# A change to a kernel

A Trainium2 kernel in raw Bass. Each change is traced through the code before it is run; then its result is given, and at the end why.

## The inputs

From the reference program:

~~~python
D_MODEL = 1024
BATCH = 1
SEQ = 256
DEPTH = 2
GRID_W = 64
CTX_LEN = 256
EPS = 1e-6
ROPE_BASE = 10000.0
ATTN_BLOCK = 128
A_HEADS = 4
A_DK = 128
A_DV = 128
A_WIDTH = A_HEADS * A_DK
HGRN_CHUNK = 16
B_HEADS = 4
B_HALF = 64
B_DV = 2 * B_HALF
B_WIDTH = B_HEADS * B_DV
EVEN_IN = 5 * A_WIDTH + 3 * B_WIDTH
C_HEADS = 16
C_KV_HEADS = 4
C_HEAD_DIM = 64
C_WINDOW = 128
ODD_IN = (C_HEADS + 2 * C_KV_HEADS) * C_HEAD_DIM
N_EXPERTS = 16
N_GROUPS = 4
EXPERTS_PER_GROUP = N_EXPERTS // N_GROUPS
TOP_K = 2
D_EXPERT = 1024
MOE_BLOCK = 128
N_EVEN = (DEPTH + 1) // 2
N_ODD = DEPTH // 2
F32 = jnp.float32
DEPTH_2 = 1
F_GROUP_W = 128
F_WIDTH = D_MODEL // 2
F_GROUPS = F_WIDTH // F_GROUP_W
D_INNER = (3 * D_MODEL) // 2
SSD_HEAD_DIM = 64
SSD_HEADS = D_INNER // SSD_HEAD_DIM
SSD_GROUPS = 4
D_STATE = 128
CONV_W = 3
CHUNK = 128
CONV_CH = D_INNER + 2 * SSD_GROUPS * D_STATE
N_BRANCH = 2
P_IN = F_WIDTH + D_INNER + CONV_CH + 2 * SSD_HEADS + N_BRANCH * D_MODEL
EC_FACTOR = 2
def setup_inputs(seed=0):
    out = dict(first_inputs(seed))
    for name, value in second_inputs(seed + 1).items():
        if name != "x":
            out[name + "_2"] = value
    return out
def setup_inputs(seed=0):
    import zlib
    import numpy as np
    out = dict(_drawn_inputs(seed))
    spreads = {}
    factors = {'hgrn_lb_logits': 3.872,
     'hgrn_onorm_g': 3.215,
     'swa_sink': 8.0,
     'norm_ffn_post_2': 4.029,
     'd_skip_2': 2.953}
    for name, (base, spread) in spreads.items():
        noise = np.random.default_rng([zlib.crc32(name.encode()), seed]).standard_normal(out[name].shape)
        drawn = base * np.exp(spread * noise) if base else spread * noise
        out[name] = __import__('jax').numpy.asarray(drawn.astype(out[name].dtype))
    for name, factor in factors.items():
        out[name] = (out[name] * factor).astype(out[name].dtype)
    return out
~~~

## The kernel

This version passes the check below. Parts that the changes do not touch are left out, as marked.

~~~python
import math
import numpy as np
import concourse.bass as bass
from concourse import mybir
P = 128
D = 1024
NS = 5
SLOT = 8 * 512
F32 = mybir.dt.float32
U32 = mybir.dt.uint32
I32 = mybir.dt.int32
F32R = mybir.dt.float32r
ALU = mybir.AluOpType
ACT = mybir.ActivationFunctionType
AX = mybir.AxisListType
# ... lines 16 to 18 left out
C_ID, C_LE, C_LT, C_GE, C_COS, C_SIN, C_ROT, C_NF, C_NB = 0, 128, 256, 384, 512, 768, 1024, 1152, 1280
# ... lines 20 to 76 left out
        self.sem, self.base, self.step = sem, base, step
    def __call__(self, n):
        return self.sem, self.base + self.step * (n + 1)
class Signals:
    def __init__(self, nc):
        self.nc, self.idle, self.made = nc, {}, 0
    def new(self, name, by, step=1):
        idle = self.idle.setdefault(by, [])
        if idle:
            sem, base = idle.pop(0)
        else:
            self.made += 1
            sem, base = self.nc.alloc_semaphore(f"{name}_{self.made}"), 0
        sig = Sig(sem, base, step)
        sig.by = by
        return sig
    def retire(self, total, *sigs):
        for s in sigs:
            self.idle[s.by].append((s.sem, s.base + s.step * total))
class Steps:
    def __init__(self, eng, sem):
        self.eng, self.sem, self.n = eng, sem, 0
    def add(self, ins):
        ins.then_inc(self.sem, 1)
        self.n += 1
# ... lines 102 to 107 left out
class Pieces:
# ... lines 109 to 111 left out
    def add(self, key, src, by, k=8, width=512):
        self.at[key] = len(self.rows)
        self.rows.append((src, by, k, width))
        self.order.append(self.count[by])
        self.count[by] += 1
    def place(self, slots, start, end, extra=(), once=(), first=0):
# ... lines 118 to 135 left out
def program(nc, I, out):
    pe, dve, act, pool, sp = nc.tensor, nc.vector, nc.scalar, nc.gpsimd, nc.sync
    S = Signals(nc)
    vs = Steps(dve, nc.alloc_semaphore("vector_step"))
    gs = Steps(pool, nc.alloc_semaphore("gpsimd_step"))
    met = {e: Steps(e, nc.alloc_semaphore(f"{n}_met")) for e, n in ((pe, "tensor"), (dve, "vector"), (act, "scalar"))}
# ... lines 142 to 161 left out
    X = fixed("X", 4 * D).rearrange("p (c d) -> p c d", c=4)
    MOD = fixed("MOD", D, parts=12)
    KC = fixed("KC", C_KEEP + 7)[:, 0:C_KEEP]
# ... lines 165 to 174 left out
    ident = KC[:, C_ID:C_ID + P]
    PS = nc.alloc_psum_tensor("PS", [P, 4096], F32)[:, :]
    def bank(i, n=1):
        return PS[:, i * 512:(i + n) * 512]
    def room(name, words, at, dt=F32, parts=P):
        assert at + words <= ROOM, (name, at + words)
        return tile(name, words, A0 + at, dt, parts)
# ... lines 182 to 192 left out
    def mm(o, l, r, start, stop, **kw):
        return pe.matmul(o, l, r, start=start, stop=stop, **kw)
# ... lines 195 to 258 left out
    W.place(range(NS), end0, end1, extra=(5, 6, 7), first=end0 + 2 * NS)
    W.place(range(NS), end1, end2, extra=(8, 9), once=(9,), first=moe2 + NS)
# ... lines 261 to 303 left out
    class Cut:
# ... lines 305 to 314 left out
        def scalar(self, i):
# ... lines 316 to 321 left out
            act.copy(self.bufs[i % len(self.bufs)][0], w).then_inc(self.high.sem, 1)
# ... lines 323 to 329 left out
        def tensor_T(self, i, outs, parts, q):
            h, l = (two(a) for a in self.bufs[i % len(self.bufs)])
            xh, xl = parts
            pe.wait_ge(*self.low(self.first + i))
            for j, o in enumerate(outs):
                sl = slice(j * P, (j + 1) * P)
                for c in range(2):
                    k = 2 * q + c
                    mm(o, h[:, c, sl], xh[:, k, :], k == 0, False)
                    mm(o, h[:, c, sl], xl[:, k, :], False, False)
                    last = mm(o, l[:, c, sl], xh[:, k, :], False, k == 7)
            last.then_inc(self.done.sem, 1)
        def tensor(self, i, outs, parts, q, first, last):
            h, l = (two(a) for a in self.bufs[i % len(self.bufs)])
            pe.wait_ge(*self.low(self.first + i))
            for o, (th, tl) in zip(outs, parts):
# ... lines 346 to 351 left out
        def tensor_row(self, i, outs, parts, k):
            h, l = (two(a) for a in self.bufs[i % len(self.bufs)])
            xh, xl = (a[:, k, :] for a in parts)
            pe.wait_ge(*self.low(self.first + i))
            for j, o in enumerate(outs):
                mm(o, xh, h[:, j, :], k == 0, False)
                mm(o, xh, l[:, j, :], False, False)
            for j, o in enumerate(outs):
                end = mm(o, xl, h[:, j, :], False, k == 7)
            end.then_inc(self.done.sem, 1)
    def two(a):
        return a.rearrange("p (c t) -> p c t", c=2)
    def of_chunk(parts, c):
        return tuple((lambda k, a=a: a[:, k, c * P:(c + 1) * P]) for a in parts)
    def normed(chunks, shift, scale, U, HT, rs, squares, there=(), mod_there=()):
# ... lines 367 to 370 left out
        squared, rooted, odd = S.new("squared", "act"), S.new("rooted", "act"), S.new("odd_turned", "act")
# ... lines 372 to 374 left out
        turned = S.new("turned", "pe")
# ... lines 376 to 381 left out
        class stage:
            def scalar():
                if squares is not None:
                    for s in there:
                        act.wait_ge(*s)
                    for i, c in enumerate(chunks):
                        if i:
                            act.wait_ge(*squared(i - 1))
                        act.activation(squares, X[:, c, :], ACT.Square, accum_out=rs[:, i:i + 1]).then_inc(squared.sem, 1)
# ... lines 391 to 393 left out
                for i in range(1, n, 2):
                    act.mul(U[:, chunks[i], :], X[:, chunks[i], :], rs[:, i:i + 1]).then_inc(odd_made.sem, 1)
                act.wait_ge(*mod_kept(0))
                for t in range(1, nb, 2):
                    act.wait_ge(*turned(t))
                    for dst, src, by, plus in of_bank(t):
                        ins = act.activation(dst, src, ACT.Identity, bias=plus, scale=by)
                    ins.then_inc(odd.sem, 1)
            def vector_mean():
# ... lines 403 to 407 left out
                dve.tensor_scalar(rs[:, 0:n], rs[:, 0:n], 1.0 / D, EPS, ALU.mult, ALU.add).then_inc(meant.sem, 1)
# ... lines 409 to 411 left out
            def vector_rows():
# ... lines 413 to 415 left out
                for i in range(0, n, 2):
                    dve.tensor_scalar(U[:, chunks[i], :], X[:, chunks[i], :], rs[:, i:i + 1], None, ALU.mult).then_inc(even_made.sem, 1)
            def vector_out():
                dve.wait_ge(*mod_kept(0))
                for t in range(0, nb, 2):
                    dve.wait_ge(*turned(t))
# ... lines 422 to 429 left out
            def tensor_mod():
                for s in mod_there:
                    pe.wait_ge(*s)
                for k in range(8):
                    last = pe.transpose(bank(7)[:, 12 * k:12 * k + 12], MOD[:, k * P:(k + 1) * P], ident[0:12, 0:12])
                last.then_inc(mod_turned.sem, 1)
            def tensor_turn(banks):
                for t in banks:
# ... lines 438 to 443 left out
                    for j in range(2):
                        k = 2 * (t % 4) + j
                        for c in range(2):
                            last = pe.transpose(bank(t)[:, 256 * j + c * P:256 * j + (c + 1) * P],
                                                U[:, 2 * r + c, k * P:(k + 1) * P], ident)
                    last.then_inc(turned.sem, 1)
# ... lines 450 to 452 left out
            ready = (even(nb // 2 - 1), odd(nb // 2 - 1))
# ... lines 454 to 456 left out
        S.retire(nb // 2, odd, even)
        S.retire(nb, turned)
        return stage
    small_top = [0]
    def small(n):
        small_top[0] += n
        return column(small_top[0] - n, n)
    def to_row(src):
        return src.rearrange("(a b) -> a b", a=1)
    def to_all(src, n):
# ... lines 467 to 473 stand in the diff
            ("ada0", 0, I["ada_b"][0], ((2, I["norm_mix_g"][0]), (8, I["norm_ffn_g"][0])), M0, range(2, 6)),
            ("ada1", 0, I["ada_b"][1], ((2, I["norm_mix_g"][1]), (8, I["norm_ffn_g"][1])), M1, range(6)),
            ("ada2", 1, I["b_mod_2"][0], ((2, I["norm_mix_pre_2"][0]), (4, I["norm_mix_post_2"][0]),
                                          (8, I["norm_ffn_pre_2"][0]), (10, I["norm_ffn_post_2"][0])), M2, range(6))):
        for h in range(2):
            MODS.append((tag, half, bias, gains, dst, js, h))
    mod_loads = [0]
    for m in MODS:
        mod_loads.append(mod_loads[-1] + 1 + 2 * len(m[3]))
    mod_set = S.new("mod_ones", "pool")
    mod_in = S.new("mod_in", "pool_q", 16)
    mod_taken, mod_done = S.new("mod_taken", "dve"), S.new("mod_done", "dve")
# ... lines 486 to 498 stand in the diff
        pool.memset(GB, 1.0).then_inc(mod_set.sem, 1)
        pool.wait_ge(*mod_set(u))
        pool.dma_start(br, bias.rearrange("(a b) -> a b", b=D)[:, sl]).then_inc(mod_in.sem, 16)
        for row, g in gains:
            for r in range(2):
                pool.dma_start(GB[row + r:row + r + 1, :], to_row(g)[:, sl]).then_inc(mod_in.sem, 16)
    def mod_tensor(u):
        tag, half, _, _, _, js, h = MODS[u]
        sums, _, br = mod_tiles(u)
        for j in js:
            w, n = piece((tag, j, h))
            pe.wait_ge(*landed(n))
            if j == js[0] and u:
                pe.wait_ge(*mod_taken(u - 1))
            for c in range(8):
                q = c % 4
                last = mm(bank(6)[32 * q:32 * q + 32, :], CP[:, half, c, 10 - 2 * j:42 - 2 * j], w[:, c, :],
                          j == js[0] and c < 4, j == js[-1] and c > 3, skip_group_check=True)
            last.then_inc(used.sem, 1)
            yield
        pe.wait_ge(*mod_taken(u))
        pe.wait_ge(*mod_in(mod_loads[u + 1] - 1))
        if u:
            pe.wait_ge(*mod_done(u - 1))
        mm(bank(7)[0:12, :], KC[:, C_SUM:C_SUM + 12], sums, True, False)
        mm(bank(7)[0:12, :], KC[0:6, C_REP:C_REP + 12], br, False, True).then_inc(mod_summed.sem, 1)
        yield
    def mod_vector(u):
        tag, _, _, _, dst, js, h = MODS[u]
        sums, GB, _ = mod_tiles(u)
        for _ in js:
            yield
        dve.wait_ge(*consumed(W.at[tag, js[-1], h]))
        dve.tensor_copy(sums, bank(6)).then_inc(mod_taken.sem, 1)
        o = MOD[:, 512 * h:512 * h + 512] if dst is None else GB
        dve.wait_ge(*mod_summed(u))
        dve.scalar_tensor_tensor(out=o, in0=bank(7)[0:12, :], scalar=KC[0:12, C_ONE:C_ONE + 1], in1=GB,
                                 op0=ALU.add, op1=ALU.mult).then_inc(mod_done.sem, 1)
        yield
    def mod_scalar(u):
        _, _, _, _, dst, js, h = MODS[u]
        _, GB, _ = mod_tiles(u)
# ... lines 541 to 543 left out
        act.dma_start(dst[:, 512 * h:512 * h + 512], GB).then_inc(mod_out.sem, 16)
        yield
    def all_of(g):
        for _ in g:
            pass
    def in_turns(*parts):
        parts = list(parts)
        while parts:
            for g in list(parts):
                for _ in g:
                    break
# ... lines 555 to 561 stand in the diff
        for n, name in enumerate(("c", "c_ctx", "c_2", "c_ctx_2")):
            v = I[name] if name in ("c_ctx", "c_ctx_2") else I[name][0]
            sp.dma_start(c_rows[8 * n:8 * n + 8, :], v.rearrange("(a b) -> a b", b=P)).then_inc(c_in.sem, 16)
        sp.dma_start(KC, I["consts"][:, 0:C_KEEP]).then_inc(consts_in.sem, 16)
        sp.dma_start(X[:, 0:2, :], I["x"][0].rearrange("(c p) d -> p c d", p=P)).then_inc(x_in.sem, 16)
        sp.dma_start(X[:, 2:4, :], I["ctx"][0].rearrange("(c p) d -> p c d", p=P)).then_inc(x_in.sem, 16)
        sync_pieces(0, end0)
    def front_tensor():
        pe.wait_ge(*c_in(3))
        pe.wait_ge(*consts_in(0))
        pe.transpose(bank(7)[:, 0:32], c_rows, ident[0:32, 0:32]).then_inc(c_turned.sem, 1)
# ... lines 573 to 600 left out
    H = chunked(room("H", 4 * D, 0), 4)
# ... lines 602 to 610 left out
    part_tiles = [room("parts", 4096, 9984 + 4096 * i, F32R) for i in range(2)]
# ... lines 612 to 614 left out
    Q, FF, FB = (fm(room(n, 2048, 2048 * i)) for i, n in enumerate(("Q", "FF", "FB")))
# ... lines 616 to 618 left out
    lbr, on, lg, lb, oml, t8 = small(128), small(128), small(24), small(8), small(8), small(8)
    keep_small = small_top[0]
    ht_out = S.new("ht_out", "act_q", 16)
    lv_in, lbr_in, on_in = (S.new(n, "pool_q", 16) for n in ("levels_in", "bounds_in", "onorm_in"))
# ... lines 623 to 632 left out
    def part_scalar(HT, HP, q):
        sl = slice(2 * q, 2 * q + 2)
        act.copy(HP[0][:, sl, :], HT[:, sl, :]).then_inc(part_high.sem, 1)
    def part_vector(HT, HP, q):
        sl = slice(2 * q, 2 * q + 2)
        dve.wait_ge(*part_high(q))
        dve.tensor_tensor(HP[1][:, sl, :], HT[:, sl, :], HP[0][:, sl, :].bitcast(F32), ALU.subtract).then_inc(part_low.sem, 1)
    def project_a_scalar():
# ... lines 641 to 648 left out
        for n in range(3):
# ... lines 650 to 658 left out
            if n == 0:
                act.wait_ge(*lb_taken(1))
                act.activation(lg, lg, ACT.Exp).then_inc(lb_exped.sem, 1)
# ... lines 662 to 695 left out
    def project_a_tensor():
# ... lines 697 to 699 left out
        pe.transpose(bank(7)[:, 0:24], lbr[0:24, :], ident[0:24, 0:24]).then_inc(lb_turned.sem, 1)
# ... lines 701 to 743 left out
    def hgrn_vector(d):
# ... lines 745 to 748 left out
        for step, c in enumerate(chunk_order(d)):
# ... lines 750 to 768 left out
            for i in range(10):
# ... lines 770 to 779 left out
                if 1 <= i < 8:
                    l = i - 1
                    e, w = es[l % 2], ws[l % 2]
                    dve.wait_ge(*R["exped"](7 * step + l))
                    if l > 1:
                        dve.wait_ge(*R["scored"](8 * step + l - 2))
# ... lines 786 to 789 left out
                if 2 <= i:
# ... lines 791 to 794 left out
                    dve.wait_ge(*R["scored"](8 * step + l))
# ... lines 796 to 803 left out
            if step:
                dve.wait_ge(*R["grow_exp"](step - 1))
                dve.wait_ge(*R["scored"](8 * step + 7))
# ... lines 807 to 835 left out
    def hgrn_scalar(d):
# ... lines 837 to 839 left out
        for step, c in enumerate(chunk_order(d)):
# ... lines 841 to 847 left out
            act.activation(et, h4(cum)[:, :, end], ACT.Exp).then_inc(R["end_exp"].sem, 1)
            for i in range(10):
                if i < 7:
# ... lines 851 to 854 left out
                    ins.then_inc(R["exped"].sem, 1)
                yield
            if step:
                act.wait_ge(*R["gathered"](8 * step + 7))
                act.activation(ee, cum, ACT.Exp).then_inc(R["grow_exp"].sem, 1)
# ... lines 860 to 863 left out
            act.activation(ee, ee, ACT.Exp).then_inc(R["left_exp"].sem, 1)
            yield
            act.wait_ge(*R["t_made"](step))
            act.copy(tA, hgrn_bank(d, 11 * step + 9)).then_inc(R["t_taken"].sem, 1)
            yield
    def hgrn_tensor(d):
        kt_, cum, ee, kk, qq, A_, tA, Sf = hgrn_tiles[d]
        S_, R = h4(Sf), recur[d]
        for step, c in enumerate(chunk_order(d)):
# ... lines 873 to 875 left out
            for i in range(10):
                if 1 <= i < 9:
# ... lines 878 to 891 left out
                    last.then_inc(R["scored"].sem, 1)
# ... lines 893 to 948 left out
    def onorm_vector():
# ... lines 950 to 960 left out
        for c in allc:
            for h in range(4):
                sl = slice(h * P, (h + 1) * P)
# ... lines 964 to 1002 left out
    def project_b_scalar():
        for q in range(4):
            act.copy(HP2[0][:, 2 * q:2 * q + 2, :], HT[:, 2 * q:2 * q + 2, :]).then_inc(part_high.sem, 1)
# ... lines 1006 to 1008 left out
        for n in range(4):
            for q in range(4):
                cutB.scalar(4 * n + q + 2)
            if n == 0:
# ... lines 1013 to 1018 left out
                act.activation(l2, l2, ACT.Exp).then_inc(lam_exped.sem, 1)
# ... lines 1020 to 1022 left out
    def project_b_vector():
# ... lines 1024 to 1034 left out
        for n in range(4):
            for q in range(4):
                cutB.vector(4 * n + q + 2)
            if n == 0:
# ... lines 1039 to 1046 left out
                dve.tensor_reduce(l2, two(lt), AX.X, ALU.add).then_inc(lam_summed.sem, 1)
# ... lines 1048 to 1063 left out
    def part_vector2(q):
        sl = slice(2 * q, 2 * q + 2)
        dve.wait_ge(*part_high(q))
        dve.tensor_tensor(HP2[1][:, sl, :], HT[:, sl, :], HP2[0][:, sl, :].bitcast(F32), ALU.subtract).then_inc(part_low.sem, 1)
# ... lines 1068 to 1100 left out
    aT = [room("weights_T", 512, 16128 + 512 * i) for i in range(2)]
# ... lines 1102 to 1104 left out
    scored, maxed = S.new("scored", "pe"), S.new("maxed", "dve")
    exped, mixed = S.new("exped", "act"), S.new("mixed", "dve")
    turned, valued = S.new("turned", "pe"), S.new("valued", "pe")
    even_taken, odd_taken, y_taken = S.new("even_taken", "dve"), S.new("odd_taken", "act"), S.new("y_taken", "dve")
# ... lines 1109 to 1116 left out
    def diff_tensor():
        def scores(u):
            qi, h = divmod(u, 4)
            k0, nk = keys_of(qi)
            if u > 1:
                pe.wait_ge(*exped(u - 2))
            for m in range(2):
                pr = slice(64 * m, 64 * m + 64)
                mm(bank(2 * (u % 2) + m)[:, 0:nk], QA[pr, h, qi * P:(qi + 1) * P], KA[pr, h, k0:k0 + nk],
                   True, True).then_inc(scored.sem, 1)
        def turn(u):
# ... lines 1128 to 1130 left out
            if u > 1:
                pe.wait_ge(*(even_taken, odd_taken)[u % 2](u // 2 - 1))
            for j in range(nk // P):
                last = pe.transpose(b[:, j * P:(j + 1) * P], Pm[0][u % 4][:, j * P:(j + 1) * P], ident)
            last.then_inc(turned.sem, 1)
        def values(u):
            qi, h = divmod(u, 4)
            k0, nk = keys_of(qi)
            pe.wait_ge(*(even_taken, odd_taken)[u % 2](u // 2))
            if h == 0 and qi > 1:
                pe.wait_ge(*y_taken(qi - 2))
# ... lines 1142 to 1144 left out
            last.then_inc(valued.sem, 1)
        staggered(16, scores, None, None, turn, values)
    def diff_scalar():
        def exps(u):
            nk, st = keys_of(u // 4)[1], sts[u % 4]
            act.wait_ge(*maxed(u))
            for m in range(2):
                ins = act.activation(Pm[m][u % 4][:, 0:nk], bank(2 * (u % 2) + m)[:, 0:nk], ACT.Exp,
                                     bias=st[:, m:m + 1], scale=0.125, accum_out=st[:, 2 + m:3 + m])
            ins.then_inc(exped.sem, 1)
        def take(u):
            nk = keys_of(u // 4)[1]
            if u % 2:
                act.wait_ge(*turned(u))
                if u > 1:
                    act.wait_ge(*valued(u - 2))
                act.copy(aT[1][:, 0:nk], bank(5)[:, 0:nk]).then_inc(odd_taken.sem, 1)
# ... lines 1162 to 1164 left out
    def diff_vector():
        def maxima(u):
            nk, st = keys_of(u // 4)[1], sts[u % 4]
            if u > 3:
                dve.wait_ge(*turned(u - 4))
            for m in range(2):
                dve.wait_ge(*scored(2 * u + m))
                vs.add(dve.tensor_reduce(st[:, m:m + 1], bank(2 * (u % 2) + m)[:, 0:nk], AX.X, ALU.max))
            dve.wait_ge(*vs.now)
            dve.tensor_scalar(st[:, 0:2], st[:, 0:2], -0.125, None, ALU.mult).then_inc(maxed.sem, 1)
        def mix(u):
            nk, st = keys_of(u // 4)[1], sts[u % 4]
            a0, a1 = (Pm[m][u % 4][:, 0:nk] for m in range(2))
            dve.wait_ge(*exped(u))
# ... lines 1179 to 1182 left out
        def take(u):
            nk = keys_of(u // 4)[1]
            if u % 2 == 0:
                dve.wait_ge(*turned(u))
                if u > 1:
                    dve.wait_ge(*valued(u - 2))
                dve.tensor_copy(aT[0][:, 0:nk], bank(4)[:, 0:nk]).then_inc(even_taken.sem, 1)
        def keep(u):
            if u % 4 == 3:
                dve.wait_ge(*valued(u))
                dve.tensor_copy(YB[:, u // 4, :], bank(6 + u // 4 % 2)).then_inc(y_taken.sem, 1)
# ... lines 1194 to 1206 left out
        for c in allc:
            for h in range(4):
                sl = slice(h * P, (h + 1) * P)
# ... lines 1210 to 1259 left out
    def wo_vector():
        for t in range(8):
            c, j = t // 2, 4 * (t % 2)
            sl = slice(c * P, (c + 1) * P)
# ... lines 1264 to 1271 left out
        for h in range(2):
            for q in range(4):
                cutW.vector(4 * h + q + 2)
            sl = slice(h * 512, h * 512 + 512)
            dve.wait_ge(*cutW.through(4 * h + 3))
            dve.wait_ge(*gate_taken(1))
            for c in allc:
# ... lines 1279 to 1281 left out
                dve.tensor_tensor(branch[c % 2], bank(k), gate_rows[c // 2][:, sl], ALU.mult).then_inc(added.sem, 1)
                dve.wait_ge(*added(k))
                dve.tensor_tensor(X[:, c, sl], X[:, c, sl], branch[c % 2], ALU.add).then_inc(gained.sem, 1)
# ... lines 1285 to 1294 left out
    def routed(layer, chunks, BL, zeroed, resume):
# ... lines 1296 to 1304 left out
        parts = room("logit_parts", 512, 8192)[:, 0:nch * P]
# ... lines 1306 to 1366 left out
        def route_scalar():
            def rows(ts):
                for t in ts:
                    c, g = divmod(t, 2)
                    act.wait_ge(*row_turned(t))
                    act.copy(H[:, c, 512 * g:512 * g + 512], bank(2 + t % 6)).then_inc(row_made.sem, 1)
# ... lines 1373 to 1381 left out
        def route_vector():
# ... lines 1383 to 1385 left out
            dve.tensor_copy(parts, bank(0)[:, 0:nch * P]).then_inc(parts_kept.sem, 1)
# ... lines 1387 to 1516 left out
        def wide_turn_tensor(B, t, src):
# ... lines 1518 to 1521 left out
            last.then_inc(B.turned.sem, 1)
        def wide_turn_scalar(B, t, dst, j):
            act.wait_ge(*B.turned(t))
            act.copy(dst[0][:, j:j + 4, :], chunked(bank(6 + t % 2), 4)).then_inc(B.high.sem, 1)
# ... lines 1526 to 1570 left out
        def wide_hidden(B, m):
            dve.wait_ge(*B.cut.through(B.first_unit(m, "u") + 7))
            for h in range(2):
                sl = slice(h * 512, h * 512 + 512)
                dve.wait_ge(*B.silu(2 * m + h))
                dve.tensor_tensor(hid[m % 2][:, sl], hid[m % 2][:, sl], bank(2 + h), ALU.mult).then_inc(B.hidden.sem, 1)
        def wide_out_scalar(B, m):
# ... lines 1578 to 1580 left out
            act.copy(yo[m % 2][:, 512:1024], bank(5)).then_inc(B.y[1].sem, 1)
# ... lines 1582 to 1683 left out
        def narrow_in_scalar(B, m):
            act.wait_ge(*B.x_turned(m))
            act.copy(xeT[m % 2], chunked(bank(4), 8)).then_inc(B.x_taken.sem, 1)
# ... lines 1687 to 1741 left out
        def fetch(m):
            if m > 1:
                pool.wait_ge(*(B.turned(B.turn_of(m - 2, "x") + 1) if wide else B.x_turned(m - 2)))
# ... lines 1745 to 1781 left out
        def more_sync(m):
            expert = nc.sync.value_load(OE[0:1, m:m + 1], min_val=0, max_val=15)
            if m > 1:
                sp.wait_ge(*(B2.turned(B2.turn_of(m - 2, "x") + 1) if wide else B2.x_turned(m - 2)))
            sp.dma_start(xe[m % 2][0:BL, :], XP[(m + 16) * BL:(m + 17) * BL, :]).then_inc(B2.xe_in[m % 2].sem, 16)
            for k, (mt, h) in enumerate(order):
# ... lines 1788 to 1833 left out
        if wide:
            S.retire(64, B.turned, B.high, B.low)
# ... lines 1836 to 1838 left out
        R = [room("row", D, D * i) for i in range(2 * nch)]
        fg = room("final_g", D, 8192)
        groups = sorted({c // 2 for c in chunks})
        row_in = [S.new(f"row_in_{i}", "pool_q", 16) for i in range(nch)]
        mod_in2 = S.new("mod_next", "pool_q", 16)
        fg_in = S.new("final_in", "pool_q", 16) if layer else None
        gate_spread, scaled = S.new("gate_spread", "pe"), S.new("scaled", "act")
        gained, x_squared = S.new("gained", "dve"), S.new("x_squared", "act")
        def combine_gpsimd():
            after_meeting(pool, after_more)
            for i, c in enumerate(chunks):
# ... lines 1850 to 1854 left out
            if layer:
                pool.dma_start(fg, to_all(I["final_norm_g"], D)).then_inc(fg_in.sem, 16)
            pool.wait_ge(*gate_spread(len(groups) - 1))
            pool.dma_start(MOD, (M1, M2)[layer]).then_inc(mod_in2.sem, 16)
        def combine_tensor():
            for r in groups:
                for h in range(2):
                    last = mm(bank(2 * r + h), ident[0:12, 10 + r:11 + r].to_broadcast([12, P]),
                              MOD[:, h * 512:h * 512 + 512], True, True)
                last.then_inc(gate_spread.sem, 1)
        def combine_scalar():
# ... lines 1866 to 1868 left out
            for i, c in enumerate(chunks):
# ... lines 1870 to 1872 left out
                act.activation(SQ, X[:, c, :], ACT.Square, accum_out=XS[:, c:c + 1]).then_inc(x_squared.sem, 1)
        def combine_vector():
            for i, c in enumerate(chunks):
# ... lines 1876 to 1880 left out
                dve.tensor_tensor(X[:, c, :], X[:, c, :], a, ALU.add).then_inc(gained.sem, 1)
# ... lines 1882 to 1889 left out
        S.retire(2, *row_in)
        S.retire(len(groups), gate_spread)
        S.retire(nch, scaled, gained, x_squared)
        return mod_in2(0), fg_in(0) if layer else None, fg
    mod_there, _, _ = routed(0, allc, P, xp_zero(2 * NZ - 17), (end0, end0 + 10))
    HT = chunked(room("HT", 8 * 512, 0), 8)
    H = chunked(room("H", 4 * D, 4096), 4)
    QC = chunked(room("QC", 2048, 4096), 8)
    KK = chunked(room("KK", 2048, 6144), 4)
    VC = chunked(room("VC", 1024, 8192), 4)
# ... lines 1900 to 1906 stand in the diff
    sts = [small(8) for _ in range(4)]
    swa_in, sink_in = S.new("window_in", "pool_q", 16), S.new("sink_in", "pool_q", 16)
    projected, rope_made = S.new("projected", "pe"), S.new("rope_made", "pe")
    raw, roped = S.new("raw", "act"), S.new("roped", "dve")
    norm1 = normed(allc, 0, 2, H, HT, XS, None, mod_there=(mod_there,))
    def qkv_done(u):
        return consumed(W.at["qkv", u // 4 if u < 8 else 2]) if u in (3, 7, 15) else projected(u - (u > 3) - (u > 7))
    def qkv_dst(u):
        return QC[:, u, :] if u < 8 else KK[:, u - 8, :] if u < 12 else VC[:, u - 12, :]
    def qkv_gpsimd():
        after_meeting(pool, met[pe].n)
        pool.dma_start(swa, two(I["consts"][:, C_SWA:C_SWA + 1024])).then_inc(swa_in.sem, 16)
# ... lines 1919 to 1945 left out
    def qkv_scalar():
        for u in range(16):
# ... lines 1948 to 1950 left out
            else:
                act.copy(qkv_dst(u), bank(u % 4)[:, 0:512 if u < 12 else 256]).then_inc(raw.sem, 1)
# ... lines 1953 to 1964 left out
    norm1.vector()
    qkv_tensor()
    qkv_scalar()
    qkv_vector()
    for eng in (pe, act, dve):
        meet(eng)
    S.retire(13, projected)
    S.retire(12, rope_made, roped)
    S.retire(16, raw)
# ... lines 1974 to 2009 stand in the diff
        def exps(p):
            qi, h, g, us = pair_of(p)
            act.wait_ge(*biased(p))
            for i, u in enumerate(us):
# ... lines 2014 to 2034 stand in the diff
            qi, h, g, us = pair_of(p)
# ... lines 2036 to 2045 stand in the diff
        def shares(p):
            qi, h, g, us = pair_of(p)
            st = sts[p % 4]
            dve.wait_ge(*exped(us[1]))
            vs.settle(dve.tensor_tensor(st[:, 2:4], st[:, 2:4], st[:, 4:6], ALU.add))
            vs.settle(dve.reciprocal(st[:, 2:4], st[:, 2:4]))
            for i, u in enumerate(us):
                dve.tensor_scalar(Sx[u % 4], Sx[u % 4], st[:, 2 + i:3 + i], None, ALU.mult).then_inc(shared.sem, 1)
        def take(p):
            qi, h, g, us = pair_of(p)
            if p % 2:
# ... lines 2057 to 2063 stand in the diff
    window_tensor()
    window_scalar()
    window_vector()
    for eng in (pe, act, dve):
        meet(eng)
    S.retire(32, scored, masked, exped, shared, turned)
    S.retire(16, biased)
    S.retire(24, odd_taken)
    S.retire(8, valued, y_taken, even_taken)
    S.retire(1, swa_in, sink_in)
    xc = (0, 1)
    gate_row = room("gate_row", D, 4096)
# ... lines 2076 to 2079 left out
    def owo_tensor():
        for h in range(2):
            last = mm(bank(6 + h), ident[0:12, 4:5].to_broadcast([12, P]), MOD[:, h * 512:h * 512 + 512], True, True)
        last.then_inc(gate_spread.sem, 1)
        for h in range(2):
            w, n = piece(("owo", h))
            pe.wait_ge(*landed(n))
            for c in xc:
                for k in range(8):
                    last = mm(bank(4 * (1 - h) + c), YT1[:, k, c * P:(c + 1) * P], w[:, k, :], k == 0, k == 7)
                last.then_inc(used.sem if c else projected.sem, 1)
    def owo_scalar():
        for c in xc:
# ... lines 2093 to 2095 left out
            act.activation(SQ, X[:, c, :], ACT.Square, accum_out=XS[:, c:c + 1]).then_inc(x_squared.sem, 1)
    def owo_vector():
# ... lines 2098 to 2100 left out
        for h in range(2):
            sl = slice(h * 512, h * 512 + 512)
            for c in xc:
# ... lines 2104 to 2107 left out
                dve.tensor_tensor(branch[c], bank(4 * (1 - h) + c), gate_row[:, sl], ALU.mult).then_inc(added.sem, 1)
                dve.wait_ge(*added(k))
                dve.tensor_tensor(X[:, c, sl], X[:, c, sl], branch[c], ALU.add).then_inc(gained.sem, 1)
# ... lines 2111 to 2119 left out
    x2_in, cw_in, ssd_in = S.new("x2_in", "pool_q", 16), S.new("conv_in", "pool_q", 16), S.new("ssd_in", "pool_q", 16)
    def second_inputs_gpsimd():
        after_meeting(pool, met[pe].n)
        pool.dma_start(X[:, 2:4, :], I["ctx_2"][0].rearrange("(c p) d -> p c d", p=P)).then_inc(x2_in.sem, 16)
# ... lines 2124 to 2138 left out
    def last_norm_vector():
        dve.tensor_scalar(XS[:, 0:2], XS[:, 0:2], 1.0 / D, EPS, ALU.mult, ALU.add).then_inc(last_scaled.sem, 1)
# ... lines 2141 to 2143 left out
        for c in xc:
            dve.scalar_tensor_tensor(out=X[:, c, :], in0=X[:, c, :], scalar=XS[:, c:c + 1], in1=fg,
# ... lines 2146 to 2153 left out
    H = chunked(room("H", 4 * D, 4096), 4)
# ... lines 2155 to 2173 left out
    even_taken, odd_taken = S.new("even_taken", "dve"), S.new("odd_taken", "act")
# ... lines 2175 to 2180 left out
    def conv_tensor():
# ... lines 2182 to 2191 left out
        def turn(ch):
            if ch < 16:
                pe.wait_ge(*conv_silu(ch))
                if ch > 1:
                    pe.wait_ge(*(even_taken, odd_taken)[ch % 2](ch // 2 - 1))
                for c in allc:
                    last = pe.transpose(bank(4 + ch % 2)[:, c * P:(c + 1) * P], conv_dst(ch)[:, c * P:(c + 1) * P], ident)
# ... lines 2199 to 2209 left out
        pe.transpose(bank(6)[:, 0:80], cwr[0:80, :], ident[0:80, 0:80]).then_inc(cw_turned.sem, 1)
# ... lines 2211 to 2217 left out
    def conv_scalar():
# ... lines 2219 to 2229 left out
        def take(ch):
            if ch < 16 and ch % 2:
                act.wait_ge(*conv_turned(ch))
                act.copy(turn_dst(ch), chunked(bank(5), 4)).then_inc(odd_taken.sem, 1)
        def sums(ch):
            if ch == 0:
# ... lines 2236 to 2238 left out
                act.activation(EA, AC, ACT.Exp).then_inc(sums_exped.sem, 1)
        act.wait_ge(*dt_negated(0))
        acts.settle(act.activation(U, U, ACT.Exp))
        act.activation(U, U, ACT.Ln, bias=1.0)
        act.activation(alog, alog, ACT.Exp).then_inc(dt_exped.sem, 1)
        act.wait_ge(*cw_taken(0))
        staggered(20, scale, silu, take, sums)
    def conv_vector():
# ... lines 2247 to 2261 left out
        def take(ch):
            if ch < 16 and ch % 2 == 0:
                dve.wait_ge(*conv_turned(ch))
                dve.tensor_copy(turn_dst(ch), chunked(bank(4), 4)).then_inc(even_taken.sem, 1)
# ... lines 2266 to 2402 left out
    def within_scalar(c):
        for u in range(12):
# ... lines 2405 to 2408 left out
            for hh in range(2):
                for d in range(2):
                    col = c * 48 + d * 24 + 2 * u + hh
                    sl = slice((hh * 2 + d) * P, (hh * 2 + d + 1) * P)
# ... lines 2413 to 2433 left out
        def add(u):
            g = u // 3
            if u % 3 == 2:
                y = Y2[:, c, g * 384:(g + 1) * 384]
                dve.wait_ge(*y_made(12 * c + u))
                dve.tensor_tensor(y, y, bank(4 + g % 2)[:, 0:384], ALU.add).then_inc(y_added.sem, 1)
# ... lines 2440 to 2467 left out
    even_taken, odd_taken = S.new("even_taken", "dve"), S.new("odd_taken", "act")
    after_ssd = met[pe].n
    def z_gpsimd():
# ... lines 2471 to 2473 left out
        pool.dma_start(bgt, to_row(I["b_gate_2"][0].rearrange("a b -> (a b)"))).then_inc(bgt_in.sem, 16)
# ... lines 2475 to 2493 left out
    def z_scalar():
# ... lines 2495 to 2500 left out
        for c in xc:
# ... lines 2502 to 2504 left out
            act.activation(junk, Y2[:, c, :], ACT.Square, accum_out=rs[:, c:c + 1]).then_inc(y_squared.sem, 1)
        act.wait_ge(*y_scaled(0))
        act.activation(rs[:, 0:2], rs[:, 0:2], ACT.Sqrt).then_inc(y_rooted.sem, 1)
        for t in (1, 3, 5):
            act.wait_ge(*y_turned(t))
            act.copy(y_turn_dst(t), chunked(bank(t), 4)).then_inc(odd_taken.sem, 1)
    def z_vector():
# ... lines 2512 to 2524 left out
        for t in (0, 2, 4):
            dve.wait_ge(*y_turned(t))
            dve.tensor_copy(y_turn_dst(t), chunked(bank(t), 4)).then_inc(even_taken.sem, 1)
# ... lines 2528 to 2543 left out
    even_taken, odd_taken = S.new("even_taken", "dve"), S.new("odd_taken", "act")
# ... lines 2545 to 2606 left out
    def branch_scalar():
        for k in range(1, 18, 2):
            act.wait_ge(*branch_made(k))
            act.copy(BRANCH_DST[k], branch_bank(k)[:, 0:branch_width(k)]).then_inc(odd_taken.sem, 1)
    def branch_vector():
        for k in range(0, 18, 2):
            dve.wait_ge(*branch_made(k))
            dve.tensor_copy(BRANCH_DST[k], branch_bank(k)[:, 0:branch_width(k)]).then_inc(even_taken.sem, 1)
# ... lines 2615 to 2627 left out
    even_taken, odd_taken = S.new("even_taken", "dve"), S.new("odd_taken", "act")
    y_squared, y_scaled, y_rooted = S.new("y_squared", "act"), S.new("y_scaled", "dve"), S.new("y_rooted", "act")
    gained, x_squared = S.new("gained", "dve"), S.new("x_squared", "act")
    def gate_tensor():
# ... lines 2632 to 2648 left out
        pe.wait_ge(*even_taken(1))
        pe.wait_ge(*odd_taken(1))
# ... lines 2651 to 2660 left out
    def gate_scalar():
# ... lines 2662 to 2667 left out
        for t in (1, 3):
            act.wait_ge(*m_turned(t))
            act.copy(MT[:, 4:8, t // 2 * P:(t // 2 + 1) * P], chunked(bank(t), 4)).then_inc(odd_taken.sem, 1)
        for h in range(2):
            act.wait_ge(*consumed(W.at["wout", h]))
            act.copy(SB[:, 1, h * 512:h * 512 + 512], bank(5 + 2 * h)).then_inc(odd_taken.sem, 1)
        for c in xc:
            act.wait_ge(*((even_taken, odd_taken)[c](3)))
            if c:
                act.wait_ge(*y_squared(0))
            act.activation(junk, SB[:, c, :], ACT.Square, accum_out=rs[:, c:c + 1]).then_inc(y_squared.sem, 1)
        act.wait_ge(*y_scaled(0))
        act.activation(rs[:, 0:2], rs[:, 0:2], ACT.Sqrt).then_inc(y_rooted.sem, 1)
        for c in xc:
# ... lines 2682 to 2684 left out
            act.activation(SQ, X[:, c, :], ACT.Square, accum_out=XS[:, c:c + 1]).then_inc(x_squared.sem, 1)
    def gate_vector():
        for k in range(8):
            j, c = divmod(k, 2)
            n = GATES[j]
            sl = slice(n % 2 * 512, n % 2 * 512 + 512)
# ... lines 2691 to 2734 left out
    parts = room("logit_parts", 256, 13312)
# ... lines 2736 to 2746 left out
    even_taken, odd_taken = S.new("even_taken", "dve"), S.new("odd_taken", "act")
# ... lines 2748 to 2862 left out
    even_taken, odd_taken, gate_spread = S.new("even_taken", "dve"), S.new("odd_taken", "act"), S.new("gate_spread", "pe")
# ... lines 2864 to 2929 left out
    def experts_vector():
        for g in range(4):
            i = g % 2
            for h in range(2):
                t, sl = 2 * g + h, slice(h * 512, h * 512 + 512)
# ... lines 2935 to 2974 left out
~~~

## The check

Each version is built for the chip and then run in the instruction-level simulator with its race detector on. The run must end, and the outputs must be finite and agree with the reference within bounds. A version can fail by a data race, a semaphore race, a deadlock, NaN or inf, wrong values, a read of memory that it has not written, or a refusal by the build. The simulator fills memory that was never written with NaN and refuses most reads of bytes that still belong to an earlier tile.

## Change 1, to the kernel above

~~~diff
--- before.py
+++ after.py
@@ -467,7 +467,7 @@
         return to_row(src).to_broadcast([P, n])
     h4 = lambda a: a.rearrange("p (h t) -> p h t", h=4)
     allc = (0, 1, 2, 3)
-    mod_place = {u: room("mod_place", 1536, 9984 if u < 2 else 12032) for u in (0, 2)}
+    mod_place = {u: room("mod_place", 1536, (9984, 14336, 12032)[u]) for u in range(3)}
     MODS = []
     for tag, half, bias, gains, dst, js in (
             ("ada0", 0, I["ada_b"][0], ((2, I["norm_mix_g"][0]), (8, I["norm_ffn_g"][0])), None, range(2)),
@@ -486,13 +486,13 @@
     mod_summed = S.new("mod_summed", "pe")
     mod_out = S.new("mod_out", "act_q", 16)
     def mod_tiles(u):
-        place = mod_place[0 if u < 2 else 2]
+        place = mod_place[min(u, 2)]
         return place[:, 0:512], place[0:12, 512:1024], place[0:6, 1024:1536]
     def mod_gpsimd(u):
         _, _, bias, gains, _, _, h = MODS[u]
         _, GB, br = mod_tiles(u)
         sl = slice(512 * h, 512 * h + 512)
-        if u:
+        if u > 1:
             pool.wait_ge(*mod_done(u - 1))
         if u > 2:
             pool.wait_ge(*mod_out(u - 3))
@@ -555,7 +555,7 @@
                 else:
                     parts.remove(g)
     c_in, consts_in, x_in = (S.new(n, "sp_q", 16) for n in ("c_in", "consts_in", "x_in"))
-    c_rows = room("c_rows", P, 11520, parts=32)
+    c_rows = room("c_rows", P, 13568, parts=32)
     ones_set, c_set = S.new("ones_set", "dve"), S.new("c_set", "dve")
     c_turned, c_made = S.new("c_turned", "pe"), S.new("c_made", "act")
     def front_sync():
@@ -1900,7 +1900,7 @@
     YT1 = chunked(room("YT1", 8 * 256, 9216), 8)
     swa = two(room("window", 1024, 11264))
     Sx = [room("weights", 512, 12288 + 512 * i) for i in range(4)]
-    aT = [[room("weights_T", 512, 14336 + 2048 * i + 512 * j) for j in range(4)] for i in range(2)]
+    aT = [room("weights_T", 2048, 14336 + 2048 * i) for i in range(2)]
     rope_t = room("rope", 256, 18944)
     small_top[0] = 0
     sink = small(16)
@@ -1974,36 +1974,40 @@
     scored, masked, biased, exped = (S.new(n, by) for n, by in (("scored", "pe"), ("masked", "dve"), ("biased", "dve"), ("exped", "act")))
     shared, turned, valued = S.new("shared", "dve"), S.new("turned", "pe"), S.new("valued", "pe")
     even_taken, odd_taken, y_taken = S.new("even_taken", "dve"), S.new("odd_taken", "act"), S.new("y_taken", "act")
-    value_bank = bank(7)[:, 0:256]
     def pair_of(p):
         return p // 8, p % 8 * 2, p // 2, (2 * p, 2 * p + 1)
+    def taken(u):
+        return odd_taken(3 * (u // 4) + u % 4) if u % 4 < 3 else even_taken(u // 4)
+    def value_bank(g):
+        return bank(6 + g % 2)[:, 0:256]
     def window_tensor():
         def scores(p):
             qi, h, g, us = pair_of(p)
-            if p:
-                pe.wait_ge(*exped(2 * p - 2))
+            if p > 1:
+                pe.wait_ge(*exped(2 * p - 3))
             for i, u in enumerate(us):
                 pr = slice(64 * i, 64 * i + 64)
-                mm(bank(u % 3), QC[pr, h // 2, qi * P:(qi + 1) * P], KK[pr, h // 4, :], True, True).then_inc(scored.sem, 1)
+                mm(bank(u % 4), QC[pr, h // 2, qi * P:(qi + 1) * P], KK[pr, h // 4, :], True, True).then_inc(scored.sem, 1)
         def turn(p):
             qi, h, g, us = pair_of(p)
             for i, u in enumerate(us):
                 pe.wait_ge(*shared(u))
+                if u > 1:
+                    pe.wait_ge(*taken(u - 2))
                 for j in range(4):
-                    if g and (h + i) % 4 == 0:
-                        pe.wait_ge(*(odd_taken(3 * g - 3 + j) if j < 3 else even_taken(g - 1)))
-                    last = pe.transpose(bank(3 + j)[:, (h + i) % 4 * P:((h + i) % 4 + 1) * P], Sx[u % 4][:, j * P:(j + 1) * P], ident)
+                    last = pe.transpose(bank(4 + i)[:, j * P:(j + 1) * P], Sx[u % 4][:, j * P:(j + 1) * P], ident)
                 last.then_inc(turned.sem, 1)
         def values(p):
             qi, h, g, us = pair_of(p)
             if p % 2:
-                if g:
-                    pe.wait_ge(*y_taken(g - 1))
+                pe.wait_ge(*odd_taken(3 * g + 2))
+                pe.wait_ge(*even_taken(g))
+                if g > 1:
+                    pe.wait_ge(*y_taken(g - 2))
                 for j in range(4):
-                    pe.wait_ge(*(odd_taken(3 * g + j) if j < 3 else even_taken(g)))
                     for odd in range(2):
-                        last = mm(value_bank[64 * odd:64 * odd + 64, :], VC[:, j, 64 * (h // 4):64 * (h // 4) + 64],
-                                  aT[g % 2][j].rearrange("p (a b q) -> p a b q", a=2, b=2)[:, :, odd, :], j == 0, j == 3)
+                        last = mm(value_bank(g)[64 * odd:64 * odd + 64, :], VC[:, j, 64 * (h // 4):64 * (h // 4) + 64],
+                                  aT[g % 2].rearrange("p (a b j q) -> p j a b q", a=2, b=2, j=4)[:, j, :, odd, :], j == 0, j == 3)
                 last.then_inc(valued.sem, 1)
         staggered(16, scores, None, turn, values)
     def window_scalar():
@@ -2014,21 +2018,21 @@
                 st = sts[p % 4]
                 if u > 3:
                     act.wait_ge(*turned(u - 4))
-                act.activation(Sx[u % 4], bank(u % 3), ACT.Exp, bias=st[:, i:i + 1], accum_out=st[:, 2 + i:3 + i])
+                act.activation(Sx[u % 4], bank(u % 4), ACT.Exp, bias=st[:, i:i + 1], accum_out=st[:, 2 + i:3 + i])
                 act.activation(st[:, 4 + i:5 + i], sink[:, h + i:h + i + 1], ACT.Exp, bias=st[:, i:i + 1]).then_inc(exped.sem, 1)
         def take(p):
             qi, h, g, us = pair_of(p)
-            if p % 2:
-                act.wait_ge(*turned(us[1]))
-                if g > 1:
-                    act.wait_ge(*valued(g - 2))
-                for j in range(3):
-                    act.copy(aT[g % 2][j], bank(3 + j)).then_inc(odd_taken.sem, 1)
+            for i, u in enumerate(us):
+                if u % 4 < 3:
+                    act.wait_ge(*turned(u))
+                    if u % 4 == 0 and g > 1:
+                        act.wait_ge(*valued(g - 2))
+                    act.copy(aT[g % 2][:, u % 4 * 512:u % 4 * 512 + 512], bank(4 + i)).then_inc(odd_taken.sem, 1)
         def keep(p):
             qi, h, g, us = pair_of(p)
             if p % 2:
                 act.wait_ge(*valued(g))
-                act.copy(YT1[:, h // 2 - 1:h // 2 + 1, qi * P:(qi + 1) * P], two(value_bank)).then_inc(y_taken.sem, 1)
+                act.copy(YT1[:, h // 2 - 1:h // 2 + 1, qi * P:(qi + 1) * P], two(value_bank(g))).then_inc(y_taken.sem, 1)
         staggered(16, exps, None, take, keep)
     def window_vector():
         def biases(p):
@@ -2036,10 +2040,10 @@
             st = sts[p % 4]
             for i, u in enumerate(us):
                 dve.wait_ge(*scored(u))
-                far = bank(u % 3)[:, (1 - qi) * P:(2 - qi) * P]
+                far = bank(u % 4)[:, (1 - qi) * P:(2 - qi) * P]
                 dve.tensor_tensor(far, far, swa[:, qi, (1 - qi) * P:(2 - qi) * P], ALU.add).then_inc(masked.sem, 1)
                 dve.wait_ge(*masked(u))
-                vs.add(dve.tensor_reduce(st[:, i:i + 1], bank(u % 3), AX.X, ALU.max))
+                vs.add(dve.tensor_reduce(st[:, i:i + 1], bank(u % 4), AX.X, ALU.max))
             dve.wait_ge(*vs.now)
             vs.settle(dve.tensor_tensor(st[:, 0:2], st[:, 0:2], sink[:, h:h + 2], ALU.max))
             dve.tensor_scalar(st[:, 0:2], st[:, 0:2], -1.0, None, ALU.mult).then_inc(biased.sem, 1)
@@ -2057,7 +2061,7 @@
                 dve.wait_ge(*turned(us[1]))
                 if g > 1:
                     dve.wait_ge(*valued(g - 2))
-                dve.tensor_copy(aT[g % 2][3], bank(6)).then_inc(even_taken.sem, 1)
+                dve.tensor_copy(aT[g % 2][:, 1536:2048], bank(5)).then_inc(even_taken.sem, 1)
         dve.wait_ge(*swa_in(0))
         dve.wait_ge(*sink_in(0))
         staggered(16, biases, shares, take)
~~~

### Trace

1. The hunks, in the diff's order.
 - Hunk 1: `mod_place` becomes three 1536-word rooms, at 9984 (u=0), 14336 (u=1) and 12032 (u≥2).
 - Hunk 2: `mod_tiles` picks `mod_place[min(u, 2)]`, and the gpsimd wait on `mod_done(u - 1)` now starts at u=2 instead of u=1.
 - Hunk 3: `c_rows` moves from 11520 to 13568.
 - Hunk 4: each `aT` entry becomes one 2048-word room.
 - Hunk 5: window PE work. Scores go to banks 0–3 (`u % 4`), transposes to banks 4–5 by `i`, and values to banks 6–7 by group. `exped`, `taken`, `odd_taken`, `even_taken` and `y_taken` waits change.
 - Hunk 6: window ACT work. One copy per u for u%4<3, and `keep` reads `value_bank(g)`.
 - Hunk 7: window DVE work. Bank `u % 4` for mask and maximum; bank 5 goes into `aT[..][1536:2048]`.

2. Rooms of hunks 1 and 3. The ranges are 9984–11520, 12032–13568, 13568–13696 (`c_rows`) and 14336–15872. None overlaps another. The next tenant of 14336 that is visible is `part_tiles[1]`, 14080–18176, and `part_tiles[0]` already covered the old rooms. Whether another front tile sits at 14336 stands in lines left out, so nothing is claimed there.

3. Data in the mod tiles. For u=1 the pool memsets GB at 14848, waits `mod_set(1)`, then loads `br` and the gain rows. Does anything of u=0 still use those bytes? u=0 uses 9984, so the removed wait is not needed for the bytes of GB. For u=2, `mod_done(1)` is still waited for, and 12032 had no earlier mod tenant. The data side closes.

4. What else did `mod_done(0)` guard? The loads of every u share one semaphore: `mod_in = S.new("mod_in", "pool_q", 16)`. `mod_loads` grows by `1 + 2 * len(gains)`. The first ada0 entry has two gains, so u=0 issues 1+4=5 loads and u=1 issues 5 more.
 PE for u=0 runs `pe.wait_ge(*mod_in(mod_loads[u + 1] - 1))`, which is `mod_in(4)`: base+80. The total after u=1 is base+160.
 Before the change the pool's `wait_ge(*mod_done(0))` stood ahead of the u=1 loads. `mod_done(0)` follows `mod_summed(0)`, which follows PE's wait for +80, so at that wait only the five u=0 loads could have counted.
 After the change `if u > 1` skips this for u=1. The pool's remaining wait in that call is `mod_set(1)`, which is its own memset. It says nothing about `mod_in` or PE.

5. Can the u=1 increments then meet the u=0 wait? On the printed lines the pool issues five u=0 loads, memsets the u=1 GB and issues five u=1 loads. PE meanwhile first consumes the weight pieces ("ada0", 0, 0) and ("ada0", 1, 0), waits `mod_taken(0)`, and only then waits for +80. Ten DMAs may be in flight on one semaphore.
 The Trainium skill's DMA page says that a DMA runs on up to 16 engines which finish independently, each adding its share. It warns that a wait can pass before the earlier DMA has landed, because a later DMA's early completions fill the count, and asks for one semaphore per slot in flight.
 Does one gpsimd queue restore the order? The same page says that two DMAs through one queue are not ordered in their writes, and that nothing orders DMAs across the 16 engines. So the increments behind +80 may be, for example, 70 from u=0 and 10 from u=1.
 On such a schedule the matmul with `br` or the DVE read of GB would see rows that have not landed. This suspicion stays open and is a failure: a wait that different increments can meet. How the calls `mod_gpsimd(0)` and `mod_gpsimd(1)` are placed is left out, but the guard printed inside the function is gone and the diff adds no other.

6. Later u. For u=2 the pool waits `mod_done(1)`. That follows PE's wait for +160, so the u=2 loads cannot fill the u=1 count. The fault is confined to u=0 against u=1. Also `mod_out(u - 3)` at u=3 is unchanged.

7. Score banks. Pair p uses banks 2p%4 and 2p%4+1. `scores(p)` waits `exped(2p-3)`, the second unit of pair p-2, which held the same banks. For p=2 that is `exped(1)`, banks 0 and 1; for p=15 it is `exped(27)`, pair 13, banks 2 and 3. `exped` follows `biased`, hence the DVE mask and maximum. This closes.

8. Transpose banks. u uses bank 4+u%2 and waits `taken(u-2)`. ACT copies come in order u%4=0,1,2 per group, so unit u is `odd_taken(3*(u//4)+u%4)`; u=4 waits `taken(2)`=`odd_taken(2)`, and u=5 waits `taken(3)`=`even_taken(0)`. The last, u=31, waits `taken(29)`=`odd_taken(22)`. All four 128-column blocks of one unit fill one 512-column bank. The totals of 24 and 8 match `S.retire(24, odd_taken)` and the retire of 8. This closes.

9. Values. Unit r=u%4 sits at columns 512r, with key block j at 128j. The rearrange `(a b j q) -> p j a b q` has a, b, j strides of 1024, 512 and 128, so r=2a+b, and `[:, j, :, odd, :]` gives [128, 2, 128], 256 columns into a 64×256 output. The head of b=`odd` goes to partitions 64·odd, as `keep` expects. The two accumulation groups lie in different quadrants, so the `first_mm` clears stay apart per the Trainium skill's PSUM page. `values` waits `odd_taken(3g+2)` and `even_taken(g)`, covering all four copies. Bank 6+g%2 is rewritten after `y_taken(g-2)`; `aT[g%2]` is rewritten by ACT at u%4=0 and by DVE after `valued(g-2)`. This closes.

10. Deadlock in the window loops. The body of `staggered` is left out; taking stage k as trailing by k, at step p PE waits on ACT and DVE work of step p-1 or earlier: `taken(2p-5)`, `shared` of pair p-2, and pair p-3's copies. ACT's `turned(2p-4)` and `valued` for pair p-3 come from PE step p. No cycle appears. Engines touch different banks at once or are ordered by the semaphores above.

11. Forecast. The window rewrite is consistent in banks, counts and layout. The removed `mod_done(0)` wait lets ten loads share `mod_in` while PE waits for the first five, which the race detector should report early in the run as a semaphore race. Stale rows, a data race, would be a consequence of the same fault, so it ranks second. Some doubt stays over the unseen call order and over how strictly queue order is modelled.

Verdict before the run: it fails with a semaphore race (chance of passing: 22 in 100).

### Result

The version failed with a semaphore race.

~~~text
SemaphoreRace: PE (I-405) waits for semaphore $120 mod_in_6 >= 80, which can be met by Pool (I-518) (incremented it to 16), Pool (I-519) (incremented it to 32), Pool (I-520) (incremented it to 48), Pool (I-521) (incremented it to 64), Pool (I-522) (incremented it to 80) and also by Pool (I-525) (incremented it to 96), Pool (I-526) (incremented it to 112), Pool (I-527) (incremented it to 128), Pool (I-528) (incremented it to 144), Pool (I-529) (incremented it to 160): on hardware the wait may pass after either.
~~~

## Trying a fix

Step 5 found it: I-405 is the wait for `mod_in(4)`, 80; I-518 to I-522 are the loads of u=0, and I-525 to I-529 those of u=1. Pool must issue the second five after the first five are counted; waiting there keeps the early memset.

~~~diff
--- before.py
+++ after.py
@@ -499,4 +499,6 @@
         pool.memset(GB, 1.0).then_inc(mod_set.sem, 1)
         pool.wait_ge(*mod_set(u))
+        if u == 1:
+            pool.wait_ge(*mod_in(mod_loads[u] - 1))
         pool.dma_start(br, bias.rearrange("(a b) -> a b", b=D)[:, sl]).then_inc(mod_in.sem, 16)
         for row, g in gains:
~~~

`mod_loads[1] - 1` is 4, so Pool waits for base+80 before any u=1 load is issued. The later increments are then ordered after the five that PE counts, without waiting for `mod_done(0)`. No count or room changes, and Pool waits only for loads already issued. The remaining risk is a fault that the early stop hid: a front tile in left-out lines at 14336, or the rewritten window loops. Chance of passing: 84 in 100.

The patched version passed the check.

The pass confirms the cause and the count of five: the semaphore race is gone. It tests no hunk alone, and the patched version was not run on a chip. The patch cures the fault, at the price of overlap between the loads of u=0 and u=1. "Pool must issue the second five after the first five are counted" is too strong: a second semaphore for u=1, with PE's wait changed to match, would also do.

## Why change 1 failed

Among DMAs on one semaphore, an increment that a wait did not count is safe only when it is ordered after the wait, or after the increments that the wait counted. Before the change, `if u: pool.wait_ge(*mod_done(u - 1))` gave the first order. Giving u=1 its own room freed the bytes, but not the shared semaphore. The message names both sets of increments, and the Trainium skill's DMA page warns that a later DMA's early completions can fill the count; a chip could read stale bias or gain rows (not run).

The trace in hindsight. The forecast was right, and by the real cause. Step 4 decided it, with `mod_in(4)`: base+80 and the wait lost at u=1; step 5 followed it to the mixed count.

Step 1 is false in "Hunk 7: window DVE work. Bank `u % 4` for mask and maximum; bank 5 goes into `aT[..][1536:2048]`": the bank 5 copy is an eighth hunk.

Step 10 took the stagger from a body left out, and step 5 left the call order of `mod_gpsimd` open. The patched version's pass supports the window rewrite in the simulator; the message settles that nothing in the failing version held the u=1 loads back until PE's wait had passed or its five loads were counted.

To carry over. When a buffer gets its own room and a wait is dropped for it, check whether that wait also kept later DMAs off a completion semaphore that an earlier wait still counts. Loads in flight together may share a semaphore when every wait on it counts all of them, as the five loads of one u do. Where a wait counts only the earlier loads, the later ones need another semaphore, or must be issued after that wait or after the increments that it counts.
